# A change to a kernel

A Trainium2 kernel in Tile. Each change is traced through the code before it is run; then its result is given, and at the end why.

## The inputs

From the reference program:

~~~python
D_MODEL = 1024
BATCH = 1
SEQ = 1024
DEPTH = 2
DEC_BATCH = 1
DEC_SEQ = 256
PAST_LEN = 128
GRID_W = 64
HEAD_DIM = 64
N_Q_HEADS = 8
N_KV_HEADS = 2
Q_PER_KV = N_Q_HEADS // N_KV_HEADS
Q_WIDTH = N_Q_HEADS * HEAD_DIM
KV_WIDTH = N_KV_HEADS * HEAD_DIM
SG_GROUPS = 8
SG_GROUP_DIM = 64
SG_WIDTH = SG_GROUPS * SG_GROUP_DIM
CHUNK = 128
Q_BLOCK = 128
D_FF = 2048
CONV_W = 3
ROPE_THETA = 10000.0
EPS = 1e-6
IN_WIDTH = Q_WIDTH + 2 * KV_WIDTH + 2 * SG_WIDTH + 2 * D_MODEL
kernel_name = "hybrid_gqa_gmlp_convffn_encoder"
_drawn_inputs = setup_inputs
def setup_inputs(seed: int = 0) -> dict:
    key = jax.random.key(seed)
    ks = jax.random.split(key, 20)
    f32 = jnp.float32
    def nrm(k, shape, fan_in):
        return jax.random.normal(k, shape, f32) * (fan_in ** -0.5)
    def gain(k, shape):
        return 1.0 + 0.02 * jax.random.normal(k, shape, f32)
    return {
        "x_prompt": jax.random.normal(ks[0], (BATCH, SEQ, D_MODEL), f32),
        "x_sample": jax.random.normal(ks[1], (DEC_BATCH, DEC_SEQ, D_MODEL), f32),
        "attn_norm_g": gain(ks[2], (DEPTH, D_MODEL)),
        "w_in": nrm(ks[3], (DEPTH, D_MODEL, IN_WIDTH), D_MODEL),
        "q_norm_g": gain(ks[4], (DEPTH, HEAD_DIM)),
        "k_norm_g": gain(ks[5], (DEPTH, HEAD_DIM)),
        "sg_norm_g": gain(ks[6], (DEPTH, SG_WIDTH)),
        "sg_w": nrm(ks[7], (DEPTH, SG_GROUPS, CHUNK, CHUNK), CHUNK),
        "sg_b": gain(ks[8], (DEPTH, SG_GROUPS, CHUNK)),
        "w_branch_a": nrm(ks[9], (DEPTH, Q_WIDTH, D_MODEL), Q_WIDTH),
        "w_branch_b": nrm(ks[10], (DEPTH, SG_WIDTH, D_MODEL), SG_WIDTH),
        "w_mix_out": nrm(ks[11], (DEPTH, D_MODEL, D_MODEL), D_MODEL),
        "ffn_norm_g": gain(ks[12], (DEPTH, D_MODEL)),
        "w_up": nrm(ks[13], (DEPTH, D_MODEL, 2 * D_FF), D_MODEL),
        "conv_w": nrm(ks[14], (DEPTH, CONV_W, 2 * D_FF), CONV_W),
        "conv_b": 0.02 * jax.random.normal(ks[15], (DEPTH, 2 * D_FF), f32),
        "w_down": nrm(ks[16], (DEPTH, D_FF, D_MODEL), D_FF),
        "final_norm_g": gain(ks[17], (D_MODEL,)),
    }
def setup_inputs(seed=0):
    import zlib
    import numpy as np
    out = dict(_drawn_inputs(seed))
    spreads = {}
    factors = {'attn_norm_g': 2.934,
     'q_norm_g': 8.0,
     'k_norm_g': 8.0,
     'sg_norm_g': 5.447,
     'sg_b': 5.84,
     'ffn_norm_g': 2.788,
     'conv_b': 2.707,
     'final_norm_g': 2.871}
    for name, (base, spread) in spreads.items():
        noise = np.random.default_rng([zlib.crc32(name.encode()), seed]).standard_normal(out[name].shape)
        drawn = base * np.exp(spread * noise) if base else spread * noise
        out[name] = __import__('jax').numpy.asarray(drawn.astype(out[name].dtype))
    for name, factor in factors.items():
        out[name] = (out[name] * factor).astype(out[name].dtype)
    return out
~~~

## The kernel

This version passes the check below. Parts that the changes do not touch are left out, as marked.

~~~python
import math
from contextlib import ExitStack
import numpy as np
import concourse.bass as bass
import concourse.tile as tile
from concourse import mybir
from concourse._compat import with_exitstack
from concourse.masks import make_identity
F32 = mybir.dt.float32
F32R = mybir.dt.float32r
AF = mybir.ActivationFunctionType
ALU = mybir.AluOpType
AX = mybir.AxisListType
P = 128
D = 1024
S_P, S_S = 1024, 256
NT = S_P + S_S
DEPTH = 2
TILE_ORDER = "mmmmmmAmm2A1t"
LAST_ORDER = "mmmmmmmAm21tAAu3AAv"
DFF = 2048
HD = 64
NH = 8
GRID_W = 64
EPS = 1e-6
GO = (0, 512, 1024)
GN = (512, 512, 256)
GORDER = (2, 0, 1)
NTILE = NT // P
TILES_PER_LAYER = 94
MIX_TILES = 46
SPLITS_PER_LAYER = MIX_TILES + 22 * 4 + 4
CQ, CK, CV, CU, CVS, CGA, CGB = 0, 512, 640, 768, 1280, 1792, 2816
C_ATT, C_FFN, C_FIN, C_SG, C_CW, C_CB = 0, 16, 32, 40, 48, 48 + 192
NCV = 48 + 192 + 64
class FM:
    def __init__(self, alloc, nk, dt, name):
        self.nk, self.dt, self.name, self.alloc = nk, dt, name, alloc
        self.slots = [None, None, None]
    def per(self, g):
        return min(self.nk, 2 if g < 2 else 4)
    def make(self, g):
        if self.slots[g] is None:
            per = self.per(g)
            self.slots[g] = [
                self.alloc([P, per, GN[g]], self.dt, f"{self.name}_{g}_{i}")
                for i in range(self.nk // per)
            ]
        return self
    def slot(self, g, i):
        return self.slots[g][i]
    def ch(self, g, k):
        per = self.per(g)
        return self.slots[g][k // per][:, k % per, :]
    def tok(self, t, k):
        g = min(t // 4, 2)
        o = t * P - GO[g]
        return self.ch(g, k)[:, o : o + P]
class FMR:
    def __init__(self, hi, lo, per=2):
        self.h, self.l, self.per, self.n = hi, lo, per, per * len(hi)
    def hi(self, k):
        return self.h[k // self.per][:, k % self.per]
    def lo(self, k):
        return self.l[k // self.per][:, k % self.per]
class SOp:
    def __init__(self, alloc, np, name):
        self.alloc, self.np, self.name = alloc, np, name
        self.a, self.b, self.c, self.d = ([None] * np for _ in range(4))
        self.s = None
    def pair(self, x, i):
        t = getattr(self, x)
        t[i] = [self.alloc([P, 2, 512], F32R, f"{self.name}{x}{j}{i}") for j in "hl"]
        return t[i]
    def b22(self, i):
        self.d[i] = self.alloc([P, 2, 512], F32R, f"{self.name}d{i}")
        return self.d[i]
    def sample(self):
        n = self.np // 2
        self.s = [[self.alloc([P, 4, 256], F32R, f"{self.name}s{j}{i}") for i in range(n)] for j in "hl"]
        return self.s
    def get(self, what, i):
        if what == "B22":
            return self.d[i][:, 0], self.d[i][:, 1]
        t, j = {"B11": ("a", 0), "B21": ("a", 1), "T1": ("b", 0), "T4": ("b", 1), "T3": ("c", 0), "T2": ("c", 1)}[what]
        h, l = getattr(self, t)[i]
        return h[:, j], l[:, j]
    def smp(self, k):
        return self.s[0][k // 4][:, k % 4], self.s[1][k // 4][:, k % 4]
LEFT = {"A11": (0, 0), "A21": (0, 1), "A12": (1, 0), "A22": (1, 1), "S2": (2, 0), "S3": (2, 1), "S4": (3, 0), "S1": (3, 1)}
@with_exitstack
def encoder_trunk(ctx, tc, xT, wts, sgw, sgb, cvec, qkg, rope, yT):
    nc = tc.nc
    ctx.enter_context(tc.manual_schedule())
    cpool = ctx.enter_context(tc.tile_pool(name="cpool", bufs=1))
    spool = ctx.enter_context(tc.tile_pool(name="spool", bufs=48))
    tpool = ctx.enter_context(tc.tile_pool(name="tpool", bufs=5))
    smpool = ctx.enter_context(tc.tile_pool(name="smpool", bufs=4))
    dpool = ctx.enter_context(tc.tile_pool(name="dpool", bufs=1, space=bass.MemoryType.DRAM))
    psum = []
    def psum_layout(doubles):
        while psum:
            psum.pop().release()
        if doubles is None:
            return
        for n, bufs in (("p2", doubles), ("p1", 8 - 2 * doubles)):
            if bufs:
                psum.append(
                    tc.alloc_tile_pool(name=n, bufs=bufs, space=bass.MemoryType.PSUM, reuse_waits="tile")
                )
    psum_layout(2)
    def salloc(shape, dt, name):
        return spool.tile(shape, dt, name=name, tag="s")
    def talloc(shape, dt, name):
        return tpool.tile(shape, dt, name=name, tag="t")
    def two():
        return psum[0].tile([P, S_P], F32, name="two", tag="two")
    def one():
        return psum[-1].tile([P, 512], F32, name="one", tag="one")
    ident = cpool.tile([P, P], F32, name="ident")
    make_identity(nc, ident)
    ones_r = cpool.tile([P, P], F32R, name="ones_r")
    ones = ones_r.bitcast(F32)
    nc.vector.memset(ones, 1.0)
    warm = cpool.tile([P, 1], F32, name="warm")
    nc.scalar.activation(out=warm, in_=ones[:, 0:1], func=AF.Identity)
    nhalf = cpool.tile([P, 16], F32, name="nhalf")
    nc.vector.memset(nhalf, -0.5)
    cv = cpool.tile([P, NCV], F32, name="cv")
# ... lines 130 to 138 left out
    class Weights:
        def __init__(self):
            self.nst = 0
            self.nsp = 0
            self.st = {}
            self.hl = {}
            self.summed = None
            self.ahead = 3
        def fetch(self, upto):
            while self.nst < min(upto, DEPTH * TILES_PER_LAYER):
                for _ in self.fetch_parts(1):
                    pass
        def fetch_parts(self, parts):
            i = self.nst
            t = spool.tile([P, 1024], F32, name=f"st{i}", tag="s")
            self.st[i] = t
            self.nst += 1
            n = 1024 // parts
            for j in range(parts):
                c = slice(j * n, (j + 1) * n)
                nc.sync.dma_start(out=t[:, c], in_=wts[i][:, c])
                yield
        def presum(self, eng=None):
            kind, r = plan[self.nsp]
            if kind != "c" or self.summed == r:
                return
            self.summed = r
            eng = eng or nc.gpsimd
            ta, tb = self.st[r], self.st[r + 1]
            a11, a21, a12, a22 = ta[:, :512], ta[:, 512:], tb[:, :512], tb[:, 512:]
            eng.tensor_tensor(out=a22, in0=a21, in1=a22, op=ALU.add)
            eng.tensor_tensor(out=a21, in0=a11, in1=a21, op=ALU.subtract)
            eng.tensor_tensor(out=a11, in0=a22, in1=a11, op=ALU.subtract)
            eng.tensor_tensor(out=a12, in0=a12, in1=a11, op=ALU.subtract)
        def split(self, engs, parts=1):
# ... lines 174 to 182 left out
            hi = spool.tile([P, 1024], F32R, name=f"wh{i}", tag="s")
            lo = spool.tile([P, 1024], F32R, name=f"wl{i}", tag="s")
# ... lines 185 to 187 left out
            for j in range(parts):
# ... lines 189 to 195 left out
                yield
        def ensure(self, upto, engs=None):
            while self.nsp < min(upto, len(plan)):
                for _ in self.split(engs or (nc.gpsimd,)):
                    pass
        def __getitem__(self, i):
            return self.hl[i]
    W = Weights()
    both = (nc.vector, nc.gpsimd)
    def wk(i, j, n):
        hi, lo = W[i]
        return hi[:, j * n : (j + 1) * n], lo[:, j * n : (j + 1) * n]
    def mm3(out, whi, wlo, mhi, mlo, start, stop, more=False):
        nc.tensor.matmul(out=out, lhsT=whi, rhs=mhi, start=start, stop=False, skip_group_check=more)
        nc.tensor.matmul(out=out, lhsT=whi, rhs=mlo, start=False, stop=False, skip_group_check=more)
        nc.tensor.matmul(out=out, lhsT=wlo, rhs=mhi, start=False, stop=stop, skip_group_check=more)
    def split_hi(out, in_):
        nc.scalar.copy(out=out, in_=in_)
    def split_lo(out, in_, hi, eng):
        eng.tensor_tensor(out=out, in0=in_, in1=hi.bitcast(F32), op=ALU.subtract)
    def rsqrt_small(dst, src, n):
        nc.gpsimd.tensor_tensor(out=dst, in0=src, in1=nhalf[:, :n], op=ALU.pow)
    deferred = []
    def pop_deferred():
        if deferred:
            deferred.pop(0)()
    def flush_deferred():
        while deferred:
            deferred.pop(0)()
    rstd_t = cpool.tile([P, 16], F32, name="rstd_t")
    class Norm:
        def __init__(self, x, gcol, hhi, hlo):
            self.x, self.gcol, self.hhi, self.hlo = x, gcol, hhi, hlo
            self.acc, self.diag = {}, {}
            self.rb = None
        def parts(self, g, k):
            self.hhi.make(g)
            self.hlo.make(g)
            xs, hi = self.x.ch(g, k), self.hhi.ch(g, k)
            gk = cv[:, self.gcol + k : self.gcol + k + 1]
            nc.scalar.activation(out=hi, in_=xs, func=AF.Identity, scale=gk)
            nc.vector.scalar_tensor_tensor(
                out=self.hlo.ch(g, k), in0=xs, scalar=gk, in1=hi.bitcast(F32),
                op0=ALU.mult, op1=ALU.subtract,
            )
        def squares(self, g, i, eng=None, later=False):
            n = GN[g]
            eng = eng or nc.gpsimd
            sq = talloc([P, 2, n], F32, f"sq{i}")
            if g < 2:
                src = self.x.slot(g, i)
            else:
                src = self.x.slot(2, i // 2)[:, 2 * (i % 2) : 2 * (i % 2) + 2, :]
            nc.scalar.activation(out=sq, in_=src, func=AF.Square)
            if i == 0:
                self.acc[g] = sq
            def add():
                acc = self.acc[g]
                if i > 0:
                    eng.tensor_tensor(out=acc, in0=acc, in1=sq, op=ALU.add)
                if i == 3:
                    eng.tensor_tensor(out=acc[:, 0], in0=acc[:, 0], in1=acc[:, 1], op=ALU.add)
            if later:
                return add
            add()
        def pair(self, g, i):
            if self.hhi is not None:
                self.parts(g, 2 * i)
                self.parts(g, 2 * i + 1)
            self.squares(g, i)
        def stat(self, g):
            n = GN[g]
            nt = n // P
            acc = self.acc.pop(g)
            ps = one()[:, :n]
            nc.tensor.matmul(out=ps, lhsT=ones, rhs=acc[:, 0], start=True, stop=True)
            own = acc[:, 1].rearrange("p (t n) -> p t n", n=P)
            nc.vector.tensor_tensor(
                out=own, in0=ps.rearrange("p (t n) -> p t n", n=P),
                in1=ident.unsqueeze(1).to_broadcast([P, nt, P]), op=ALU.mult,
            )
            v = smpool.tile([P, 4], F32, name="nv", tag="nv")[:, :nt]
            nc.vector.tensor_reduce(out=v, in_=own, axis=AX.X, op=ALU.add)
            nc.vector.tensor_scalar(
                out=v, in0=v, scalar1=1.0 / D, scalar2=EPS, op0=ALU.mult, op1=ALU.add
            )
            rsqrt_small(rstd_t[:, 4 * g : 4 * g + nt], v, nt)
        def spread(self, g):
            nt = GN[g] // P
            r = rstd_t[:, 4 * g : 4 * g + nt]
            r2 = smpool.tile([P, 2, 4], F32R, name="r2", tag="r2")
            nc.vector.tensor_copy(out=r2[:, 0, :nt], in_=r)
            nc.vector.tensor_tensor(
                out=r2[:, 1, :nt], in0=r, in1=r2[:, 0, :nt].bitcast(F32), op=ALU.subtract
            )
            self.diag[g] = d = talloc([P, 2, nt, P], F32R, "diag")
            for j in range(2):
                nc.vector.tensor_tensor(
                    out=d[:, j], in0=ident.unsqueeze(1).to_broadcast([P, nt, P]),
                    in1=r2[:, j, :nt].bitcast(F32).unsqueeze(2).to_broadcast([P, nt, P]), op=ALU.mult,
                )
        def bcast(self, g):
            n = GN[g]
            ps = one()[:, :n]
            d = self.diag.pop(g)
            for j in range(2):
                nc.tensor.matmul(
                    out=ps, lhsT=ones_r, rhs=d[:, j].rearrange("p a b -> p (a b)"),
                    start=(j == 0), stop=(j == 1),
                )
            if self.rb is None:
                self.rb = talloc([P, NT], F32, "rstd_b")
            nc.scalar.copy(out=self.rb[:, GO[g] : GO[g] + n], in_=ps)
# ... lines 309 to 326 left out
    def feature_group(ps, g, wb, ahi, alo, nk):
        out = ps[0][:, GO[g] : GO[g] + GN[g]] if g < 2 else ps[1][:, : GN[2]]
        for k in range(nk):
            whi, wlo = wb(k)
            mm3(out, whi, wlo, ahi.ch(g, k), alo.ch(g, k), k == 0, k == nk - 1)
    def feature_chunk(wb, ahi, alo, nk, order=GORDER):
        ps = (two(), one())
        for g in order:
            feature_group(ps, g, wb, ahi, alo, nk)
        return ps
    def times(out, ps, in1):
        return [
            lambda: nc.vector.tensor_tensor(out=out[:, :S_P], in0=ps[0], in1=in1[:, :S_P], op=ALU.mult),
            lambda: nc.vector.tensor_tensor(
                out=out[:, S_P:], in0=ps[1][:, :S_S], in1=in1[:, S_P:], op=ALU.mult
            ),
        ]
    def run(fs):
        for f in fs:
            f()
    def token_rows(ps, t, wi, per, n):
        for k in range(8):
            token_k(ps, t, k, wi, per, n)
            yield k
    def token_k(ps, t, k, wi, per, n):
        whi, wlo = wk(wi + k // per, k % per, n)
        nc.tensor.matmul(out=ps, lhsT=hhi.tok(t, k), rhs=whi, start=(k == 0), stop=False)
        nc.tensor.matmul(out=ps, lhsT=hhi.tok(t, k), rhs=wlo, start=False, stop=False)
        nc.tensor.matmul(out=ps, lhsT=hlo.tok(t, k), rhs=whi, start=False, stop=(k == 7))
    def move_x(src, dst, xx, g, load, only=None):
        per = xx.per(g)
        for i in range(8 // per) if only is None else (only,):
            d = (src if load else dst)[i * per * P : (i + 1) * per * P, GO[g] : GO[g] + GN[g]].rearrange(
                "(c p) n -> p c n", p=P
            )
            if load:
                nc.sync.dma_start(out=xx.slot(g, i), in_=d)
            else:
                nc.sync.dma_start(out=d, in_=xx.slot(g, i))
    x = FM(salloc, 8, F32, "x0")
    hhi, hlo = FM(salloc, 8, F32R, "hh0"), FM(salloc, 8, F32R, "hl0")
    norm = Norm(x, C_ATT, hhi, hlo)
# ... lines 369 to 393 left out
    for l in range(DEPTH):
# ... lines 395 to 397 left out
        else:
            xs_dram = dpool.tile([D, NT], F32, name="xspill")
# ... lines 400 to 402 left out
        sgw_t = spool.tile([P, 1024], F32, name="sgw_t", tag="s")
        nc.sync.dma_start(out=sgw_t, in_=sgw[l])
        sgb_t = spool.tile([P, 4, P], F32, name="sgb_t", tag="s")
# ... lines 406 to 409 left out
        def vs_mm(t, last=False):
            vps[t] = one()
            for k in token_rows(vps[t], t, wb0, 2, 512):
                if last and k % 2 == 1:
                    W.ensure(wb0 + 4 + k // 2 + 1, both)
        def vs_post(t):
# ... lines 416 to 420 left out
            ss = smpool.tile([P, 1], F32, name="vss", tag="vss")
            nc.scalar.activation(out=sq, in_=dst, func=AF.Square, accum_out=ss)
            v = smpool.tile([P, 1], F32, name="vv", tag="vv")
# ... lines 424 to 426 left out
            r = smpool.tile([P, 1], F32, name="vr", tag="vr")
# ... lines 428 to 530 left out
        for c in range(8):
# ... lines 532 to 543 left out
            d = dpool.tile([P, NT], F32, name=f"tbd{l}_{c}")
# ... lines 545 to 548 left out
        for i in range(2):
            r = spool.tile([P, 2, 8, HD], F32, name=f"rope{i}", tag="s")
# ... lines 551 to 561 left out
        for c in range(8):
# ... lines 563 to 567 left out
            d = dpool.tile([P, NT], F32, name=f"gad{l}_{c}")
            nc.sync.dma_start(out=d, in_=sg)
            ga_d.append(d)
        def rope1(src, nh, i, t, tmp):
# ... lines 572 to 575 left out
            ss = smpool.tile([P, 8], F32, name="qss", tag="qss")
            r = smpool.tile([P, 8], F32, name="qr", tag="qr")
# ... lines 578 to 602 left out
        def rope2(ts, r, nh):
            t1, sq = ts
            nc.gpsimd.tensor_tensor(out=t1, in0=t1, in1=sq, op=ALU.add)
            t3 = t1.rearrange("p (h d) -> p h d", d=HD)
            nc.gpsimd.tensor_tensor(
                out=t3, in0=t3, in1=r.unsqueeze(2).to_broadcast([P, nh, HD]), op=ALU.mult
            )
            return t3
# ... lines 611 to 616 left out
        def first_queries(a, b):
            a.ps, b.ps = one(), one()
            for h in range(2):
                for job in (a, b):
                    for k in range(4 * h, 4 * h + 4):
                        token_k(job.ps, job.t, k, qi, 2, 512)
                    if h == 1 or job is b:
                        yield
        class QTile:
            def __init__(self, t):
                self.t = t
            def mm(self):
                self.ps = one()
                for _ in token_rows(self.ps, self.t, qi, 2, 512):
                    yield
            def s1(self):
                tmp = talloc([P, 1280], F32, "rt")
                self.t3, self.r = rope1(self.ps, NH, 0, self.t, tmp)
            def s2(self):
                self.t3 = rope2(self.t3, self.r, NH)
# ... lines 637 to 655 left out
            def __init__(self, t):
                self.t = t
            def mm(self):
                self.ps = one()
                for _ in token_rows(self.ps[:, :256], self.t, kvi, 4, 256):
                    pass
# ... lines 662 to 681 left out
            def s2(self):
                self.t3 = rope2(self.t3, self.r, 2)
# ... lines 684 to 700 left out
        class Unit:
            def __init__(self, t, hp):
                self.t, self.hp, self.kv = t, hp, hp // 2
                self.nk = 1024 if t < 8 else 256
                self.p, self.m, self.s = [None, None], [None, None], [None, None]
                self.ps = [None, None]
                self.pT = None
            def scores(self, a):
# ... lines 709 to 717 left out
                m = smpool.tile([P, 1], F32, name="mx", tag="mx")
# ... lines 719 to 722 left out
            def expo(self, a):
# ... lines 724 to 729 left out
                s = smpool.tile([P, 1], F32, name="sm", tag="sm")
# ... lines 731 to 735 left out
            def scale(self, a):
                r = smpool.tile([P, 1], F32, name="rs", tag="rs")
                nc.vector.reciprocal(out=r, in_=self.s[a])
                p = self.p[a][:, : self.nk]
                nc.gpsimd.tensor_scalar(
                    out=p, in0=p, scalar1=r, scalar2=1.0, op0=ALU.mult, op1=ALU.mult
                )
            def transposes(self, a):
                nb = self.nk // P
                if self.pT is None and self.t >= 8:
                    pt = talloc([P, 2, 2, 256], F32R, "pTs")
                    self.pT = [[pt[:, 0], pt[:, 1]]]
                elif self.pT is None:
                    self.pT = []
                    for b in range(0, nb, 4):
# ... lines 751 to 754 left out
                for b in range(0, nb, 4):
# ... lines 756 to 761 left out
                    hi = self.pT[b // 4][0][:, :, a * P : (a + 1) * P]
                    lo = self.pT[b // 4][1][:, :, a * P : (a + 1) * P]
                    nc.scalar.copy(out=hi, in_=ps[:, :n])
                    nc.vector.tensor_tensor(
                        out=lo, in0=ps[:, :n], in1=hi.bitcast(F32), op=ALU.subtract
                    )
            def pv(self, part):
                nb = self.nk // P
                if part == 0:
                    self.po = one()[:, :256]
                for b in range(nb * part // 2, nb * (part + 1) // 2):
                    kt = b if self.t < 8 else 8 + b
                    lhsT = vG[kt // 4][:, kt % 4, self.kv]
                    for j in range(2):
                        nc.tensor.matmul(
                            out=self.po, lhsT=lhsT, rhs=self.pT[b // 4][j][:, b % 4],
                            start=(b == 0 and j == 0), stop=(b == nb - 1 and j == 1),
                        )
            def out1(self):
                ps = self.po
                self.ot = ot = smpool.tile([P, 2, P], F32, name="ot", tag="ot", bufs=2)
                nc.scalar.copy(out=ot[0:64, 0], in_=ps[64:128, 0:128])
                nc.scalar.copy(out=ot[64:128, 0], in_=ps[0:64, 128:256])
            def out2(self):
                ps, ot = self.po, self.ot
                for a in range(2):
                    rows = slice(64 * a, 64 * a + 64)
                    nc.vector.tensor_tensor(
                        out=ot[rows, 1], in0=ps[rows, a * P : (a + 1) * P], in1=ot[rows, 0], op=ALU.add
                    )
            def out3(self):
                ot = self.ot
                g = min(self.t // 4, 2)
                ohi.make(g)
                olo.make(g)
                hi = ohi.tok(self.t, self.hp)
                nc.scalar.copy(out=hi, in_=ot[:, 1])
                nc.gpsimd.tensor_tensor(
                    out=olo.tok(self.t, self.hp), in0=ot[:, 1], in1=hi.bitcast(F32), op=ALU.subtract
                )
# ... lines 802 to 804 left out
        def stage(f, n):
            if n < nh:
                u, a = heads[n]
                f(u, a)
        def attention_step(n):
# ... lines 810 to 818 left out
            if n % 2 == 1:
                stage(Unit.scale, n + 1)
            if n >= 6 and n % 2 == 0:
                heads[n - 6][0].out3()
            if n >= 3:
                heads[n - 3][0].pv(1 - n % 2)
            if n >= 5 and n % 2 == 1:
                heads[n - 5][0].out2()
            if n >= 4 and n % 2 == 0:
                heads[n - 4][0].out1()
            stage(Unit.transposes, n)
            stage(Unit.expo, n + 2)
        W.ensure(qi + 2)
        jobs = [KVTile(t) for t in torder] + [QTile(t) for t in torder]
        n = NTILE
        for i, job in enumerate(jobs[:n]):
# ... lines 835 to 839 left out
            job.s1()
        W.ensure(qi + 4, both)
        mm = first_queries(jobs[n], jobs[n + 1])
        next(mm)
# ... lines 844 to 853 left out
        def do(c, i):
            nonlocal step
            if c == "m":
                if i not in mms:
                    mms[i] = jobs[i].mm()
                next(mms[i])
            elif c in "tu":
                jobs[i - 2].tr()
            elif c == "v":
                jobs[i - 1].tr()
            elif c in "23":
                jobs[i - 1].s2()
            elif c == "1":
                jobs[i].s1()
            elif i >= n + 3:
                attention_step(step)
                step += 1
# ... lines 871 to 878 left out
        for n in range(step, nh):
            attention_step(n)
            if 24 <= n < 40:
                if n % 4 == 0:
                    prep = W.split((nc.gpsimd,), 4)
                next(prep)
        units[-3].out3()
# ... lines 886 to 890 left out
        def last_pv():
            u = units[-1]
            u.pv(0)
            u.pv(1)
            u.out1()
            u.out2()
            u.out3()
        x = FM(salloc, 8, F32, f"xm{l}")
        gates = {}
        def load_gates(c):
            a = talloc([P, NT], F32, "ga_s")
            b = talloc([P, NT], F32, "tb_s")
            nc.sync.dma_start(out=a, in_=ga_d[c])
            nc.sync.dma_start(out=b, in_=tb_d[c])
            gates[c] = (a, b)
        def operand(n, name):
            out = []
            for g in range(2):
                out.append(FMR([salloc([P, 2, 512], F32R, f"{name}h{g}") for _ in range(n // 2)],
                               [salloc([P, 2, 512], F32R, f"{name}l{g}") for _ in range(n // 2)]))
            s2 = [salloc([P, 2, 2, 256], F32R, f"{name}2") for _ in range(n // 2)]
            out.append(FMR([a[:, 0] for a in s2], [a[:, 1] for a in s2]))
            return out
        def put(op, k, buf):
            for g in range(3):
                src = buf[:, GO[g] : GO[g] + GN[g]]
                split_hi(op[g].hi(k), src)
                split_lo(op[g].lo(k), src, op[g].hi(k), nc.gpsimd)
        def merge(c, tile_i, op, k, later, mid=None):
            ps = (two(), one())
            for g in (2, 0, 1):
                if g == 1 and mid is not None:
                    mid()
                feature_group(ps, g, lambda k: wk(tile_i, (c % 2) * 4 + k, P), ohi, olo, 4)
            a, b = gates.pop(c)
            def fin():
                put(op, k, a)
                if c + 2 < 8:
                    load_gates(c + 2)
            fs = times(a, ps, a) + [
                lambda: nc.gpsimd.tensor_tensor(out=a, in0=a, in1=b, op=ALU.add),
                fin,
            ]
            if later:
                deferred.extend(fs)
            else:
                run(fs)
        def accumulate(op, g, oc, wblock, xx):
            ps = one()[:, : GN[g]]
            n = op[g].n
            for k in range(n):
                whi, wlo = wblock(oc, k)
                mm3(ps, whi, wlo, op[g].hi(k), op[g].lo(k), k == 0, k == n - 1)
            dst = xx.ch(g, oc)
            nc.vector.tensor_tensor(out=dst, in0=dst, in1=ps, op=ALU.add)
            pop_deferred()
        def round_mid(op, tile_i, xx):
            wblock = lambda oc, k: wk(tile_i + oc // 4, (oc % 4) * 2 + k, P)
            for oc in range(8):
                for g in range(3):
                    accumulate(op, g, oc, wblock, xx)
                if oc % 4 == 3:
                    W.ensure(tile_i + oc // 4 + 4)
            flush_deferred()
        def round_last(op, tile_i, xx, nm, final=False, hook=None, order=None):
            n = op[0].n
            per = 8 // n
            wblock = lambda oc, k: wk(tile_i + oc // per, (oc % per) * n + k, P)
            W.ensure(tile_i + n)
            order = order or ((0, 1, 2) if final else GORDER)
            eng = nc.vector if final else nc.gpsimd
            add = None
            for gi, g in enumerate(order):
                p = order[gi - 1] if gi else None
                for oc in range(8):
                    accumulate(op, g, oc, wblock, xx)
                    if add is not None:
                        add()
                        add = None
                    if hook is not None:
                        hook(gi, g, oc)
                        if gi == 2 and oc % per == per - 1:
                            W.ensure(tile_i + 4 + oc // per + 1, (nc.vector,))
                        continue
                    if final and gi and oc == 2:
                        nm.stat(p)
                        nm.spread(p)
                    if final and gi and oc == 3 + gi:
                        nm.bcast(p)
                        deferred.extend(nm.finish(p, yT))
                    if not final and gi == 1 and oc == 4:
                        nm.stat(p)
                    if oc % 2 == 1:
                        if nm.hhi is not None:
                            nm.parts(g, oc - 1)
                            nm.parts(g, oc)
                        if final:
                            add = nm.squares(g, oc // 2, eng, True)
                        elif gi > 0:
                            nm.squares(g, oc // 2, eng)
                    if not final and gi == 0 and oc == 7:
                        for i in range(4):
                            nm.squares(g, i, eng)
                    if not final and gi == 2 and oc == 1:
                        nm.spread(order[0])
                    if gi == 2 and oc % per == per - 1:
                        W.ensure(tile_i + 4 + oc // per + 1, (nc.vector,))
            if final:
                add()
                pop_deferred()
                nm.stat(2)
                flush_deferred()
                nm.spread(2)
                nm.bcast(2)
                run(nm.finish(2, yT))
            flush_deferred()
        load_gates(0)
        for g in range(3):
            x.make(g)
            move_x(xs_dram, None, x, g, True)
        wi = wb0 + 34
        m0 = operand(2, "m0")
        merge(0, wi, m0, 0, False, mid=last_pv)
        load_gates(1)
        units = heads = None
        merge(1, wi, m0, 1, False)
        W.ensure(wi + 4)
        m1 = operand(2, "m1")
        merge(2, wi + 1, m1, 0, False)
        merge(3, wi + 1, m1, 1, True)
        W.ensure(wi + 5)
        round_mid(m0, wi + 2, x)
        m0 = None
        m2 = operand(4, "m2")
        for c in range(4, 8):
            merge(c, wi + 4 + (c - 4) // 2, m2, c - 4, c == 7)
            if c % 2 == 1:
                W.ensure(wi + 8 + (c - 4) // 2)
        round_mid(m1, wi + 6, x)
        kG = vG = qT = m1 = None
        norm = Norm(x, C_FFN + 8 * l, None, None)
        hop = SOp(salloc, 4, "h")
        xs2 = dpool.tile([D, NT], F32, name="xmid")
        def hnorm(g, k):
            xk = x.ch(g, k)
            nc.vector.scalar_tensor_tensor(
                out=xk, in0=xk, scalar=cv[:, norm.gcol + k : norm.gcol + k + 1],
                in1=norm.rb[:, GO[g] : GO[g] + GN[g]], op0=ALU.mult, op1=ALU.mult,
            )
        def split2(t, src, eng):
            split_hi(t[0], src)
            split_lo(t[1], src, t[0], eng)
        def h_sample(i):
            for k in range(4 * i, 4 * i + 4):
                hnorm(2, k)
            if i == 0:
                hop.sample()
            split2((hop.s[0][i], hop.s[1][i]), x.slot(2, i), nc.gpsimd)
        def h_pair(g, i):
            for k in (2 * i, 2 * i + 1):
                hnorm(g, k)
        def split_both(t, src):
            split_hi(t[0], src)
            return [
                lambda j=j, e=e: split_lo(t[1][:, j], src[:, j], t[0][:, j], e)
                for j, e in ((0, nc.vector), (1, nc.gpsimd))
            ]
        def b22(o, i, op, eng):
            d = op.b22(i)
            split_hi(d[:, 0], o[:, 1])
            split_lo(d[:, 1], o[:, 1], d[:, 0], eng)
        def sums_first(e, o, eng):
            eng.tensor_tensor(out=e[:, 0], in0=o[:, 0], in1=e[:, 0], op=ALU.subtract)
            eng.tensor_tensor(out=o[:, 0], in0=o[:, 1], in1=o[:, 0], op=ALU.subtract)
            eng.tensor_tensor(out=o[:, 1], in0=o[:, 1], in1=e[:, 0], op=ALU.subtract)
        def sum_t4(e, o, eng):
            eng.tensor_tensor(out=e[:, 1], in0=e[:, 1], in1=o[:, 1], op=ALU.subtract)
        def h_hook(gi, g, oc):
            i = oc // 2
            if oc % 2 == 1 and not (g == 2 and oc % 4 == 1):
                move_x(None, xs2, x, g, False, only=i if g < 2 else oc // 4)
            if oc % 2 == 1:
                norm.squares(g, i, nc.vector if gi == 2 else nc.gpsimd)
            if gi == 1:
                if oc == 3:
                    norm.stat(1)
                elif oc == 4:
                    norm.spread(1)
                elif oc == 6:
                    norm.bcast(1)
                elif oc == 7:
                    h_pair(1, 0)
            elif gi == 2:
                if oc == 0:
                    h_pair(1, 1)
                elif oc == 1:
                    norm.stat(2)
                    h_pair(1, 2)
                elif oc == 2:
                    norm.spread(2)
                    h_pair(1, 3)
                elif oc == 3:
                    norm.bcast(2)
                    h_sample(0)
                elif oc == 4:
                    h_sample(1)
                elif oc < 7:
                    for q in (2 * oc - 10, 2 * oc - 9):
                        b22(x.slot(1, q), q, hop, nc.gpsimd)
        W.ahead = 4
        round_last(m2, wi + 8, x, norm, hook=h_hook, order=(1, 2, 0))
        wi += 12
        m2 = ohi = olo = None
        class Product:
            def __init__(self, v, b0, op):
                self.v, self.b0, self.op = v, b0, op
                self.x = self.y = self.z = self.s = None
            def w(self, what, i):
                t, half = LEFT[what]
                hi, lo = W[self.v[t]]
                o = half * 512 + (self.b0 + i) * P
                return hi[:, o : o + P], lo[:, o : o + P]
            def mm(self, out, left, right, more=False):
                for i in range(self.op.np):
                    whi, wlo = self.w(left, i)
                    bhi, blo = self.op.get(right, i)
                    mm3(out, whi, wlo, bhi, blo, not more and i == 0, i == self.op.np - 1, more)
            def first(self):
                self.x, self.y = one(), one()
                for i in range(self.op.np):
                    for out, left, right in ((self.x, "A11", "B11"), (self.y, "A12", "B21")):
                        mm3(out, *self.w(left, i), *self.op.get(right, i), i == 0, i == self.op.np - 1)
            def direct_steps(self):
                self.s = one()
                n = 2 * self.op.np
                for m, ws in enumerate((("A11", "A12"), ("A21", "A22"))):
                    out = self.s[:, 256 * m : 256 * m + 256]
                    for k in range(n):
                        mm3(out, *self.w(ws[k % 2], k // 2), *self.op.smp(k), k == 0, k == n - 1)
                        if k % (n // 2) == n // 2 - 1:
                            yield
            def direct(self):
                for _ in self.direct_steps():
                    pass
            def p6(self):
                self.mm(self.x, "S2", "T2", True)
            def p5(self):
                self.z = one()
                self.mm(self.z, "S1", "T1")
            def p7(self):
                self.mm(self.x, "S3", "T3", True)
            def p4(self):
                self.mm(self.y, "A22", "T4")
            def p3(self):
                self.mm(self.z, "S4", "B22", True)
        final = l == DEPTH - 1
        actd = dpool.tile([DFF, NT], F32, name="actd")
        class Up:
            def __init__(self, j, v):
                self.j, self.p = j, Product(v, 0, hop)
                self.raw = [None, None]
                self.raw_s = None
                self.dst = [None, None]
                self.tap = [None, None]
            def alloc_raw(self, m):
                if self.raw[m] is None:
                    if self.j == 0:
                        t = talloc([P, NT], F32, "raw")
                        self.raw[m] = t[:, :S_P]
                    else:
                        self.raw[m] = salloc([P, S_P], F32, "raw")
                return self.raw[m]
            def part(self, m, half):
                return self.alloc_raw(m)[:, 512 * half : 512 * half + 512]
            def snap(self, m, half):
                nc.scalar.copy(out=self.part(m, half), in_=self.p.x)
            def add(self, m, half, ps, src=None):
                o = self.part(m, half)
                nc.vector.tensor_tensor(out=o, in0=o if src is None else src, in1=ps, op=ALU.add)
            def sample(self):
                if self.raw_s is None:
                    self.raw_s = salloc([P, 2, S_S], F32, "raw_s")
                nc.scalar.copy(out=self.raw_s, in_=self.p.s.rearrange("p (m n) -> p m n", n=S_S))
            def c22(self):
                self.snap(1, 0)
                self.add(1, 1, self.p.z, self.part(1, 0))
            def c21(self):
                self.add(1, 0, self.p.y)
            def c12(self):
                self.add(0, 1, self.p.z)
            def conv(self, m):
                c = self.j + 16 * m
                c0 = C_CW + l * 96 + c
                w0, w1, w2 = (cv[:, c0 + 32 * i : c0 + 32 * i + 1] for i in range(3))
                bias = cv[:, C_CB + l * 32 + c : C_CB + l * 32 + c + 1]
                d = self.dst[m] = talloc([P, NT], F32, "conv")
                r, rs = self.raw[m], self.raw_s[:, m]
                nc.scalar.activation(out=d[:, :S_P], in_=r, func=AF.Identity, scale=w1, bias=bias)
                nc.scalar.activation(out=d[:, S_P:], in_=rs, func=AF.Identity, scale=w1, bias=bias)
                self.tap[m] = (w0, w2)
            def taps(self, m):
                d, r, rs = self.dst[m], self.raw[m], self.raw_s[:, m]
                for src, o, n in ((r, 0, S_P), (rs, S_P, S_S)):
                    for shift, w in ((-1, self.tap[m][0]), (1, self.tap[m][1])):
                        a, b = (1, n) if shift < 0 else (0, n - 1)
                        nc.vector.scalar_tensor_tensor(
                            out=d[:, o + a : o + b], in0=src[:, a + shift : b + shift], scalar=w,
                            in1=d[:, o + a : o + b], op0=ALU.mult, op1=ALU.add,
                        )
                self.raw[m] = None
            def gelu(self):
                nc.scalar.activation(out=self.dst[0], in_=self.dst[0], func=AF.Gelu_apprx_tanh)
            def act(self):
                g, v = self.dst
                nc.vector.tensor_tensor(out=v, in0=v, in1=g, op=ALU.mult)
                nc.sync.dma_start(out=actd[self.j * P : (self.j + 1) * P], in_=v)
                self.dst = self.raw_s = None
        class Round:
            def __init__(self, r, alloc):
                self.r, self.alloc = r, alloc
                self.op = SOp(salloc, 2, f"a{r}")
            def load(self):
                rows = slice(4 * self.r * P, (4 * self.r + 4) * P)
                self.e = [self.alloc([P, 2, 512], F32, "ae") for _ in range(2)]
                self.o = [self.alloc([P, 2, 512], F32, "ao") for _ in range(2)]
                self.sm = salloc([P, 4, S_S], F32, "as")
                for i in range(2):
                    for t, o in ((self.e[i], 0), (self.o[i], 512)):
                        rr = slice((4 * self.r + 2 * i) * P, (4 * self.r + 2 * i + 2) * P)
                        nc.sync.dma_start(out=t, in_=actd[rr, o : o + 512].rearrange("(c p) n -> p c n", p=P))
                nc.sync.dma_start(out=self.sm, in_=actd[rows, S_P:].rearrange("(c p) n -> p c n", p=P))
            def sample(self):
                s = self.op.sample()
                split2((s[0][0], s[1][0]), self.sm, nc.vector)
            def a(self, i):
                split2(self.op.pair("a", i), self.e[i], nc.vector)
            def sums(self, i):
                b22(self.o[i], i, self.op, nc.vector)
                sums_first(self.e[i], self.o[i], nc.vector)
                sum_t4(self.e[i], self.o[i], nc.vector)
            def b(self, i):
                split2(self.op.pair("b", i), self.e[i], nc.vector)
            def c(self, i):
                split2(self.op.pair("c", i), self.o[i], nc.vector)
            def direct(self):
                n = f"a{self.r}"
                g = [[[None] * 2, [None] * 2] for _ in range(2)]
                def step(h, i):
                    t = [salloc([P, 2, 512], F32R, f"{n}{j}{h}{i}") for j in "hl"]
                    g[h][0][i], g[h][1][i] = t
                    split2(t, (self.e, self.o)[h][i], nc.vector)
                self.sample()
                for h in range(2):
                    for i in range(2):
                        step(h, i)
                return [FMR(*g[0]), FMR(*g[1]), FMR(self.op.s[0], self.op.s[1], 4)]
        v0 = wi
        psum_layout(0)
        def group_tiles(j):
            return [v0 + i for i in ((0, 1, 4, 5), (2, 3, 6, 7))[j]] if j < 2 else [v0 + 4 * j + i for i in range(4)]
        ups = [Up(j, group_tiles(j)) for j in range(2)]
        d0, d1 = (u.p.direct_steps() for u in ups)
        W.presum()
        next(d0)
        next(d0)
        norm.stat(0)
        next(d0)
        next(d0)
        norm.spread(0)
        next(d1)
        norm.bcast(0)
        for _ in d1:
            pass
        los = []
        for i in range(4):
            h_pair(0, i)
            run(los)
            los = split_both(hop.pair("a", i), x.slot(0, i))
        run(los)
        for u in ups:
            u.p.first()
            u.snap(0, 0)
            u.sample()
        W.ensure(v0 + 5)
        los = []
        for i in range(4):
            sums_first(x.slot(0, i), x.slot(1, i), nc.vector)
            run(los)
            los = split_both(hop.pair("c", i), x.slot(1, i))[::-1]
        run(los)
        W.ensure(v0 + 6)
        los = []
        for i in range(4):
            sum_t4(x.slot(0, i), x.slot(1, i), nc.gpsimd)
            run(los)
            los = split_both(hop.pair("b", i), x.slot(0, i))
        run(los)
        W.ensure(v0 + 7)
        x = None
        for u in ups:
            u.add(0, 0, u.p.y)
        prev = None
        rounds = [Round(r, salloc if r == 0 else talloc) for r in range(4)]
        for j in range(16):
            v = v0 + 4 * j
            if j < 2:
                u = ups[j]
            else:
                u = Up(j, group_tiles(j))
                u.p.first()
                u.p.direct()
            if j > 0:
                prev.conv(0)
                prev.conv(1)
                if j > 1:
                    u.snap(0, 0)
                    W.ensure(v + 4)
                prev.taps(0)
                prev.gelu()
                if j > 1:
                    u.add(0, 0, u.p.y)
                prev.taps(1)
                prev.act()
                if j > 1:
                    u.sample()
                W.ensure(v + 5)
            if j == 15:
                rounds[0].load()
                for i in range(2):
                    rounds[0].a(i)
                rounds[0].sample()
            u.p.p6()
            u.snap(0, 1)
            u.p.p5()
            u.p.p7()
            u.c22()
            W.ensure(v + (8 if j == 0 else 6))
            W.presum()
            u.p.p4()
            u.c21()
# ... lines 1331 to 1343 left out
        prev.conv(1)
        W.ensure(v0 + 68)
        prev.taps(0)
        prev.gelu()
        prev.taps(1)
        prev.act()
        hop = prev = u = None
        def add_x(g, k, ps):
            dst = x.ch(g, k)
            nc.vector.tensor_tensor(out=dst, in0=dst, in1=ps, op=ALU.add)
        wi = v0 + 64
        last = None
        for r in range(3):
            rd = rounds[r]
            nx = rounds[r + 1]
            for q in range(2):
                ps = [Product(range(wi, wi + 4), 2 * m, rd.op) for m in range(2)]
                for m, p in enumerate(ps):
                    k = 4 * q + 2 * m
# ... lines 1363 to 1367 left out
                    add_x(2, k + 1, p.s[:, 256:])
                    if q == 0 and m == 0:
                        nx.load()
                    if m == 0:
                        W.ensure(wi + 4)
                W.ensure(wi + 5)
                if q == 1 and r < 2:
                    for i in range(2):
                        nx.b(i)
                for m, p in enumerate(ps):
# ... lines 1378 to 1384 left out
                    if m == 1:
                        W.ensure(wi + 6)
                        W.presum()
                        if q == 1 and r < 2:
                            for i in range(2):
                                nx.c(i)
# ... lines 1391 to 1394 left out
                    add_x(1, k, p.z)
                if q == 0 and r < 2:
                    for i in range(2):
                        nx.a(i)
                    nx.sample()
                    for i in range(2):
                        nx.sums(i)
                elif q == 1 and r == 2:
                    last = nx.direct()
                wi += 4
        if not final:
            hhi, hlo = FM(salloc, 8, F32R, "hhn"), FM(salloc, 8, F32R, "hln")
# ... lines 1407 to 1410 left out
        rounds = rd = nx = None
        round_last(last, wi, x, norm, final)
        psum_layout(None if final else 2)
        last = None
# ... lines 1415 to 1417 left out
    def cols(w, c0, n, ks):
        return w[ks, :, c0 : c0 + n].transpose(1, 0, 2).reshape(P, -1)
    def kblock(w, c0):
        return cols(w, c0, P, slice(0, 8))
# ... lines 1422 to 1425 left out
    def branch(w, c):
        w4 = w.reshape(4, P, D)
        return np.concatenate([cols(w4, (c + j) * P, P, slice(0, 4)) for j in range(2)], axis=1)
# ... lines 1429 to 1438 left out
    def rnd(w, r):
        wr = w.reshape(-1, P, D)[2 * r : 2 * r + 2]
        a = wr.reshape(2, P, 8, P).transpose(1, 2, 0, 3)
        return [a[:, :4].reshape(P, 1024), a[:, 4:].reshape(P, 1024)]
# ... lines 1443 to 1448 left out
    def last4(w):
        w = w.transpose(1, 2, 0, 3)
        return [w[:, 2 * i : 2 * i + 2].reshape(P, 1024) for i in range(4)]
    out.extend(last4(wm.reshape(8, P, 8, P)[4:]))
    def group(w, ks, ms):
        for par in range(2):
            blocks = [
                w[k[par], :, m[j] * P : (m[j] + 1) * P] for j in range(2) for m in ms for k in ks
            ]
            out.append(np.concatenate(blocks, axis=1))
# ... lines 1459 to 1468 left out
def _rope_tables():
    half = HD // 2
    t = np.arange(S_P)
    freq = np.float32(10000.0) ** (-np.arange(0, half, 2).astype(np.float32) / np.float32(half))
    freq = freq.astype(np.float32)
    ar = (t // GRID_W).astype(np.float32)[:, None] * freq[None, :]
    ac = (t % GRID_W).astype(np.float32)[:, None] * freq[None, :]
    cos = np.concatenate([np.cos(ar), np.cos(ar), np.cos(ac), np.cos(ac)], axis=1)
    sin = np.concatenate([-np.sin(ar), np.sin(ar), -np.sin(ac), np.sin(ac)], axis=1)
    tab = np.stack([cos, sin]).astype(np.float32).reshape(2, 8, P, HD)
    return np.ascontiguousarray(tab.transpose(2, 0, 1, 3))
# ... lines 1480 to 1495 left out
    def fcol(v):
        return v.reshape(-1, P).T
# ... lines 1498 to 1512 left out
_INS = ["xT", "wts", "sgw", "sgb", "cvec", "qkg", "rope"]
def kernel(**inputs):
# ... lines 1515 to 1522 left out
    for name in _INS:
        arr = lay[name]
        arrays[f"in_{name}_dram"] = arr
        args.append(
            nc.dram_tensor(f"in_{name}_dram", arr.shape, mybir.dt.from_np(arr.dtype), kind="ExternalInput").ap()
        )
    args.append(nc.dram_tensor("out_0_dram", (D, NT), F32, kind="ExternalOutput").ap())
# ... lines 1530 to 1538 left out
~~~

## The check

Each version is built for the chip and then run in the instruction-level simulator with its race detector on. The run must end, and the outputs must be finite and agree with the reference within bounds. A version can fail by a data race, a semaphore race, a deadlock, NaN or inf, wrong values, a read of memory that it has not written, or a refusal by the build. The simulator fills memory that was never written with NaN and refuses most reads of bytes that still belong to an earlier tile. Tile gives a tile its slot at its first write; tiles of one tag take their slots in the order in which the code first writes them, while other ready work may be reordered; a deadlock over slots is found when the kernel is built. The race detector takes semaphore waits and drains, with what follows from them, as order. Queue order serves between TensorE's matmuls and transposes, except in the row-tile case below; on another engine it does not order a compute instruction's write after an earlier compute instruction's read, whatever the distance. It also counts as data races, when nothing orders them, two engines on one PSUM bank and 32-partition quadrant, reads included; two matmuls from different row tiles of one tiling mode into one bank and quadrant; and two Pool instructions in which different Q7 cores both read or both write the same 16 partitions, the cores being counted from each operand's start partition. A wait on an engine's compute instruction covers its earlier compute instructions. Most reads of SBUF or PSUM bytes last written under another tensor's name are refused, padding included.

## Change 1, to the kernel above

~~~diff
--- before.py
+++ after.py
@@ -969,8 +969,6 @@
                         add = None
                     if hook is not None:
                         hook(gi, g, oc)
-                        if gi == 2 and oc % per == per - 1:
-                            W.ensure(tile_i + 4 + oc // per + 1, (nc.vector,))
                         continue
                     if final and gi and oc == 2:
                         nm.stat(p)
@@ -1070,33 +1068,39 @@
             if oc % 2 == 1 and not (g == 2 and oc % 4 == 1):
                 move_x(None, xs2, x, g, False, only=i if g < 2 else oc // 4)
             if oc % 2 == 1:
-                norm.squares(g, i, nc.vector if gi == 2 else nc.gpsimd)
-            if gi == 1:
-                if oc == 3:
+                norm.squares(g, i, nc.gpsimd if gi == 2 and oc < 4 else nc.vector)
+            if gi == 0:
+                if oc % 2 == 1:
+                    W.ensure(wi + 13 + i)
+                if oc == 7:
+                    W.presum()
+            elif gi == 1:
+                if oc == 1:
                     norm.stat(1)
+                elif oc == 3:
+                    norm.spread(1)
                 elif oc == 4:
-                    norm.spread(1)
-                elif oc == 6:
                     norm.bcast(1)
-                elif oc == 7:
-                    h_pair(1, 0)
-            elif gi == 2:
+                    W.ensure(wi + 17)
+                elif oc > 5:
+                    h_pair(1, oc - 6)
+            else:
                 if oc == 0:
-                    h_pair(1, 1)
-                elif oc == 1:
                     norm.stat(2)
                     h_pair(1, 2)
-                elif oc == 2:
+                elif oc == 1:
                     norm.spread(2)
                     h_pair(1, 3)
-                elif oc == 3:
+                elif oc == 2:
                     norm.bcast(2)
                     h_sample(0)
-                elif oc == 4:
+                elif oc == 3:
                     h_sample(1)
-                elif oc < 7:
-                    for q in (2 * oc - 10, 2 * oc - 9):
+                elif oc < 6:
+                    for q in (2 * oc - 8, 2 * oc - 7):
                         b22(x.slot(1, q), q, hop, nc.gpsimd)
+                    if oc == 5:
+                        W.ensure(wi + 18)
         W.ahead = 4
         round_last(m2, wi + 8, x, norm, hook=h_hook, order=(1, 2, 0))
         wi += 12
@@ -1250,7 +1254,6 @@
             return [v0 + i for i in ((0, 1, 4, 5), (2, 3, 6, 7))[j]] if j < 2 else [v0 + 4 * j + i for i in range(4)]
         ups = [Up(j, group_tiles(j)) for j in range(2)]
         d0, d1 = (u.p.direct_steps() for u in ups)
-        W.presum()
         next(d0)
         next(d0)
         norm.stat(0)
@@ -1269,22 +1272,28 @@
         run(los)
         for u in ups:
             u.p.first()
-            u.snap(0, 0)
-            u.sample()
-        W.ensure(v0 + 5)
         los = []
         for i in range(4):
             sums_first(x.slot(0, i), x.slot(1, i), nc.vector)
             run(los)
             los = split_both(hop.pair("c", i), x.slot(1, i))[::-1]
         run(los)
-        W.ensure(v0 + 6)
-        los = []
+        ups[0].snap(0, 0)
         for i in range(4):
-            sum_t4(x.slot(0, i), x.slot(1, i), nc.gpsimd)
-            run(los)
-            los = split_both(hop.pair("b", i), x.slot(0, i))
-        run(los)
+            e = x.slot(0, i)
+            h, lo = hop.pair("b", i)
+            split_hi(h[:, 0], e[:, 0])
+            split_lo(lo[:, 0], e[:, 0], h[:, 0], nc.vector if i % 2 else nc.gpsimd)
+        for i in range(4):
+            e = x.slot(0, i)
+            sum_t4(e, x.slot(1, i), nc.vector)
+            h, lo = hop.b[i]
+            split_hi(h[:, 1], e[:, 1])
+            split_lo(lo[:, 1], e[:, 1], h[:, 1], nc.gpsimd)
+        for u in ups:
+            u.sample()
+        ups[1].snap(0, 0)
+        W.presum(nc.vector)
         W.ensure(v0 + 7)
         x = None
         for u in ups:
~~~

### Trace

1. The diff, hunk by hunk.
 - `round_last`: the hooked path loses its `W.ensure(..., (nc.vector,))` at gi 2.
 - `h_hook`: the engine of `squares` changes. Weight splits move to gi 0, 1 and 2, using tag "s" and tiles wi+12 to wi+17. `stat`, `spread`, `bcast`, `h_pair`, `h_sample` and `b22` move earlier, using tags "t", "s" and "one".
 - Before `next(d0)`: `W.presum()` goes.
 - After `first()`: `snap` and `sample` move later, and `W.ensure(v0+5)` and `W.ensure(v0+6)` go. The "b" pairs are split in two loops: half 0 of all four first, then `sum_t4` and half 1. `W.presum(nc.vector)` is added.

2. Weight indices. `h_hook` reads the enclosing `wi` before `wi += 12`, so v0 = wi+12. Are all tiles split before use?
 - At gi 0, `W.ensure(wi + 13 + i)` with i = 0..3 splits v0, v0+1, v0+2 and v0+3. `presum` at oc 7 then sees `nsp` = v0+4.
 - `group_tiles` gives (0,1,4,5) and (2,3,6,7), so v0+4 is the first summed tile of group 0.
 - gi 1, oc 4 splits v0+4; gi 2, oc 5 splits v0+5.
 - The late `presum(nc.vector)` sees v0+6, the first summed tile of group 1, and `ensure(v0 + 7)` splits it.
 - `p6` of j = 0 needs v0+4 and `p5` needs v0+5; both exist. v0+7 follows from the j = 0 `W.ensure(v + 8)`. The indices hold.
 - The `split` lines that might drop old entries of `hl` are left out, so whether tile wi+8 can still be looked up at gi 2 is not shown.

3. Hook data order, with order (1, 2, 0).
 - Group 1 is squared and spilled at gi 0. `stat(1)` comes at gi 1 oc 1, `spread` at oc 3, `bcast` at oc 4, and `h_pair(1, 0)` and `(1, 1)` at oc 6 and 7. `rb` for group 1 is written before `hnorm` reads it.
 - Group 2's last `squares` (i = 3) and its spill are at gi 1 oc 7. `stat(2)` is at gi 2 oc 0, `bcast(2)` at oc 2 before `h_sample(0)`.
 - `b22` runs at oc 4 for q = 0, 1 and at oc 5 for q = 2, 3, after `h_pair(1, 3)` at oc 1.
 - The mixed-engine adds into `acc` share a tile, so Tile places their waits. No stale read.

4. PSUM under `psum_layout(0)`: eight "one" banks. Both `s` tiles and four x/y tiles make six. `bcast(0)` and `stat(0)` take a bank each and end before `first()`. `sample` and both `snap(0, 0)` still precede the first `p6` and `p5`, so z makes at most seven. Enough.

5. Operands. `split_hi(h[:, 0], e[:, 0])` is a ScalarE copy from SBUF to SBUF. `split_lo` on GpSimd touches SBUF only. `hop.b[i]` is the list stored by `pair`. Half 0 of `e` is final after `sums_first`, and `sum_t4` writes `e[:, 1]` before its split. Values match the old T1 and T4.

6. Tag "s" while the hook runs, 48 slots of 4 KiB. Does the earlier splitting overfill it?
 - At gi 0 oc 7: x 10, m2 at most 10, old weights 8, v0 to v0+3 8, group staging 4. That is 40, plus look-ahead.
 - At gi 2 oc 3: x 9, m2's group 0 4, old weights at most 8, five new tiles 10, staging 4, `hop.sample` 4. That is 39.
 - Old weights leave as `b22` adds four. These fit; the exact look-ahead sits in unseen lines.

7. Tag "s" in the rewritten "b" loop. What still has a later reader when the last of the eight `hop.pair("b", i)` tiles gets its first write?
 - Loop 1 writes h and lo for i = 0..3 before any `sum_t4`. Loop 2 reads `e[:, 1]` of x.slot(0, i) and, in `sum_t4`, `o[:, 1]` of x.slot(1, i). So all eight x tiles stay: 8.
 - `hop` holds s 4, d 4, a 8, c 8, b 8 = 32. `a` and `s` are read again by `first()` and `direct()` from j = 2; d, c and b are read by `p3` to `p7`.
 - Weights: v0 and v0+2 (A11, A21) are finished after `first()`. v0+1 and v0+3 hold A22 for `p4`; v0+4 and v0+5 serve `p6`, `p7`, `p5` and `p3`. Four tiles of hi and lo: 8.
 - Staging: `presum(nc.vector)` later rewrites `self.st[r]` and `self.st[r + 1]` of group 1: 2.
 - Sum: 8 + 32 + 8 + 2 = 50, without look-ahead staging. `ups[0].raw` is tag "t" and does not count.

8. Does the old order give the same sum? There, `sum_t4(i)` ran before pair i was written, and lo of i-1 was done by then.
 - At i = 0: 24 + 2 b + 7 x = 33. At i = 3: 24 + 7 b + 1 x = 32, plus lo 3 afterwards.
 - Adding raw and two raw_s (3), weights 8 and staging 2 gives 46. That fits 48, so the counting method agrees with the kernel that passes, and the split into two loops raises the need.

9. Can anything free two slots before i = 3 gets its tiles? After i = 2, at most 48 are held. The i = 3 writes need a release from x (by `sum_t4` and loop 2's splits), from staging (`presum` and later splits) or from weights (`p3` to `p7`). In code order all of these follow. `split_hi` of i = 3 is on ScalarE ahead of loop 2's copies; `split_lo` of i = 3 is on VectorE ahead of `sum_t4`. With `tc.manual_schedule()` and that order, the VectorE queue cannot pass the blocked instruction, and the Trainium skill states VectorE is strict FIFO. Only a scheduler that lifts `sum_t4` above loop 1 would free x.slot(1, ·); the printed lines do not show one.

10. Weighing. Indices, values, PSUM and engine legality close. The "s" tag needs 50 tiles against `bufs=48` at the last "b" pair, and every release follows it in code order. The forecast is a slot deadlock found at build. The remaining doubt is reordering of `sum_t4`.

Verdict before the run: it deadlocks (chance of passing: 27 in 100).

### Result

The version deadlocked.

~~~text
DeadlockException: Deadlock detected!
Tile hbh2_8531 (needed by I-8533, InstTensorCopy from kernel.py::213) is waiting for a slot of tag 's' of pool 'spool' (bufs=48); all of that tag's slots are held by hah0_8411, hah1_8418, hah2_8425, hah3_8432, hal0_8412, hal1_8419, hal2_8426, hal3_8433, hbh0_8523, hbh1_8527, hbl0_8524, hbl1_8528, hch0_8492, hch1_8500, hch2_8508, hch3_8516, hcl0_8493, hcl1_8501, hcl2_8509, hcl3_8517, hd0_8219, hd1_8222, hd2_8243, hd3_8246, hsh0_8175, hsh1_8176, hsl0_8177, hsl1_8178, st48_7799, st49_7801, st50_8049, st51_8253, wh47_7870, wh49_7943, wh50_8045, wh51_8249, wl47_7871, wl49_7944, wl50_8046, wl51_8250 [cut]
If the tiles on a line above must be live at the same time, raise bufs= for their tag or give some of them another tag.
  line 1539, in kernel: with _tile.TileContext(nc) as tc:
~~~

## Trying a fix

Step 7 found this fault, one pair late. `hbh2_8531` waits behind 40 printed holders, four of them staging tiles `st48` to `st51`; the message is cut, and the remaining eight are the x tiles. Merging the two "b" loops supplies the releases between pairs and keeps the half-wise splits.

~~~diff
--- before.py
+++ after.py
@@ -1285,8 +1285,5 @@
             split_hi(h[:, 0], e[:, 0])
             split_lo(lo[:, 0], e[:, 0], h[:, 0], nc.vector if i % 2 else nc.gpsimd)
-        for i in range(4):
-            e = x.slot(0, i)
             sum_t4(e, x.slot(1, i), nc.vector)
-            h, lo = hop.b[i]
             split_hi(h[:, 1], e[:, 1])
             split_lo(lo[:, 1], e[:, 1], h[:, 1], nc.gpsimd)
~~~

Before the loop 44 slots are held. Each pair adds two, and its `sum_t4` and splits then release two x tiles, so the peak is 46. Afterwards two `raw_s` and one `raw` bring 47, and `W.ensure(v0 + 7)` wants two more, as the passing kernel did; later products release weights. That tight spot, resting on left-out `split` lines, and faults the deadlock may have hidden in the moved hook work are the remaining risks. Chance of passing: 80 in 100.

The patched version passed the check.

The run confirms the merged loop; the patched version was not run on a chip. It cures the slot fault and keeps the half-wise splits, but gives up splitting half 0 of all four pairs before the first `sum_t4`. "the remaining eight are the x tiles" is an inference. "the peak is 46" counts in code order, with look-ahead staging resting on left-out lines; the run printed no slot total.

## Why change 1 failed

A slot is taken at a tile's first write and kept until its last access. A loop that fills a tag therefore needs, for any write that finds the tag full, a release that does not depend on that write. The passing kernel had this order: `sum_t4(i)`, the last reader of `x.slot(1, i)`, stood before pair i's first write, and `x.slot(0, i)` ended with that pair's splits.

On a chip. The build stops while the instructions are being ordered, so no program exists and nothing reaches a chip.

The trace in hindsight. The forecast was right. Steps 7 and 9 decided it, by the count and by the queue order of the releases.

Step 9, "After i = 2, at most 48 are held", is false. With four staging tiles the count would be 50, so the build stopped at i = 2. Step 10's "at the last "b" pair" is therefore wrong too: it was the third.

Step 8, "24 + 2 b + 7 x = 33", is false. lo 0 waited in `los`, so it is 24 + 1 + 7 = 32; 33 comes only at lo 3. Its 46 also leaves out look-ahead staging; two such tiles would make it 48, which still fits.

Step 7's 50 left out look-ahead too; with two such tiles the need is 52. Its four weight tiles match the message. The doubt about lifting `sum_t4` is settled: the build did not. Step 2's lookup of wi+8 rested on left-out lines; the patched version, which leaves the hook as changed, passed.

To carry over. When a loop that fills new tiles of a shared tag is separated from the step that ends its source tiles, count that tag's slots at each first write, look-ahead staging included. Then check whether every release stands behind the blocked write: in its own queue, behind an instruction that waits for the blocked tile's data, or behind a later first write of the tag that must wait its turn.
